# A change to a kernel

A Trainium2 kernel in Tile. Each change is traced through the code before it is run; then its result is given, and at the end why.

## The inputs

From the reference program:

~~~python
D_MODEL = 1024
BATCH = 1
SEQ = 1024
DEPTH = 1
DEC_BATCH = 8
DEC_SEQ = 1
PAST_LEN = 4096
PAGE_SIZE = 128
GLA_HEADS = 4
GLA_DK = 64
GLA_DV = 128
GLA_GATE_RANK = 16
GLA_GATE_NORM = 16.0
GLA_CHUNK = 64
MLA_HEADS = 4
MLA_NOPE = 128
MLA_ROPE = 64
MLA_V = 128
MLA_Q_RANK = 256
MLA_KV_RANK = 128
ROPE_THETA = 10000.0
Q_BLOCK = 128
MLA_SCALE = 1.0 / math.sqrt(MLA_NOPE + MLA_ROPE)
D_FF = 2816
EPS = 1e-6
GLA_WIDTH = GLA_HEADS * GLA_DV
MLA_WIDTH = MLA_HEADS * MLA_V
MIX_WIDTH = GLA_WIDTH + MLA_WIDTH
IN_SPLITS = (GLA_HEADS * GLA_DK, GLA_HEADS * GLA_DK, GLA_WIDTH, GLA_WIDTH, GLA_GATE_RANK,
             MLA_Q_RANK, MLA_KV_RANK, MLA_ROPE)
IN_WIDTH = sum(IN_SPLITS)
kernel_name = "hymba_gla_mla_macaron_step"
_first_inputs = setup_inputs
_narrow_inputs = setup_inputs
~~~

The reference program's inputs, by name, type and shape:

~~~text
x_prompt: float32 [1, 1024, 1024]
x_sample: float32 [8, 1, 1024]
cache_kv: float32 [1, 320, 128, 128]
cache_pe: float32 [1, 320, 128, 64]
state_gla: float32 [1, 8, 4, 64, 128]
page_table: int32 [8, 32]
ffn1_norm_w: float32 [1, 1024]
ffn1_w_gate: float32 [1, 1024, 2816]
ffn1_w_up: float32 [1, 1024, 2816]
ffn1_w_down: float32 [1, 2816, 1024]
mix_norm_w: float32 [1, 1024]
w_in: float32 [1, 1024, 2000]
gla_w_a_up: float32 [1, 16, 256]
gla_b_a: float32 [1, 256]
gla_norm_w: float32 [1, 128]
mla_q_norm_w: float32 [1, 256]
mla_w_uq: float32 [1, 256, 768]
mla_kv_norm_w: float32 [1, 128]
mla_w_uk: float32 [1, 128, 4, 128]
mla_w_uv: float32 [1, 128, 4, 128]
w_out: float32 [1, 1024, 1024]
ffn2_norm_w: float32 [1, 1024]
ffn2_w_gate: float32 [1, 1024, 2816]
ffn2_w_up: float32 [1, 1024, 2816]
ffn2_w_down: float32 [1, 2816, 1024]
final_norm_w: float32 [1024]
~~~

## The kernel

This version passes the check below. Parts that the changes do not touch are left out, as marked.

~~~python
import math
from contextlib import ExitStack
import numpy as np
import concourse.bass as bass
import concourse.tile as tile
from concourse import mybir
from concourse._compat import with_exitstack
F32 = mybir.dt.float32
F32R = mybir.dt.float32r
BF = mybir.dt.bfloat16
I32 = mybir.dt.int32
U8 = mybir.dt.uint8
AF = mybir.ActivationFunctionType
OP = mybir.AluOpType
AX = mybir.AxisListType
PSUM = bass.MemoryType.PSUM
DRAM = bass.MemoryType.DRAM
P = 128
D = 1024
KD = D // P
SEQ = 1024
NS = 8
T = SEQ + NS
BL = 260
# ... lines 25 to 27 left out
NP = FF // P // 2
# ... lines 29 to 31 left out
PAST = 4096
NPOOL = 320
NEG = -1.0e30
COL_Q, COL_K, COL_V, COL_G, COL_A, COL_CQ, COL_CKV, COL_KPE = 0, 256, 512, 1024, 1536, 1552, 1808, 1936
# ... lines 36 to 63 left out
def hybrid_step(ctx: ExitStack, tc: tile.TileContext, I, O, C):
    nc = tc.nc
    V, S, PE, GP = nc.vector, nc.scalar, nc.tensor, nc.gpsimd
    ld = nc.sync
    def pool(name, bufs=1, **kw):
# ... lines 69 to 74 left out
    def split(out_h, out_l, src, eng=V):
        S.activation(out_h, src, AF.Copy)
        eng.tensor_sub(out_l, src, out_h)
    def mm3(ps, pairs):
        n = 3 * len(pairs)
        i = 0
        for wh, wl, xh, xl in pairs:
            for w_, x_ in ((wh, xh), (wh, xl), (wl, xh)):
                PE.matmul(ps, w_, x_, start=i == 0, stop=i == n - 1)
                i += 1
    const = ctx.enter_context(tc.tile_pool(name="const", bufs=1))
    dram = ctx.enter_context(tc.tile_pool(name="dram", bufs=1, space=DRAM))
    ident = const.tile([P, P], F32, name="ident")
# ... lines 88 to 103 left out
    def sumsq(acc, sqp, src, m, n, eng=None):
# ... lines 105 to 111 left out
        ps = rbank()
# ... lines 113 to 120 left out
    def spread_all(R, r, sqp, L, scale=1.0):
# ... lines 122 to 128 left out
    def rstd(R, acc, sqp, s, inv_n, scale=1.0):
# ... lines 130 to 133 left out
    def spread(r, sqp, ps, n, scale=1.0):
# ... lines 135 to 139 left out
        raw = rawp.tile([P, KD, P], F32, name="raw", tag="raw")
# ... lines 141 to 145 left out
    N = [(cs.stop - cs.start) // 2 for cs in CH]
# ... lines 147 to 157 left out
                h, l = [pl.tile([P, 4, n], F32R, name=f"b{z}{i}", bufs=1) for z in "hl"]
# ... lines 159 to 178 left out
    def left_blocks(w, p, plain=False):
        raw = []
        for j in range(2):
            t = rawp.tile([P, 4, 2 * P], F32, name="raw", tag="raw")
# ... lines 183 to 195 left out
        s1, s2, s4 = [cr.tile([P, 4, P], F32, name="sl", tag="sl", bufs=3) for _ in range(3)]
# ... lines 197 to 212 left out
                p = pab.tile([P, 512], F32, name="pp", tag="pp")[:, :n]
# ... lines 214 to 234 left out
                p = pab.tile([P, 512], F32, name="pp", tag="pp")[:, :n]
# ... lines 236 to 238 left out
    def first_steps(wg, wu, B, k0, loaded, between=None):
# ... lines 240 to 250 left out
    KG = [list(range(k, min(k + 2, NP))) for k in range(0, NP, 2)]
    NT = N[0] + N[1]
# ... lines 253 to 263 left out
    def gate_up(wg, wu, B, k0, start, loaded):
        steps = [(p, (0, 1)) for p in range(k0, NP)] + [(p, (1,)) for p in range(k0)]
# ... lines 266 to 290 left out
    def down(Q, order, U, x, each, last_split):
# ... lines 292 to 295 left out
        def make(b, g):
            _, place, how = plan[b]
# ... lines 298 to 300 left out
        def load(b, g):
            i, place, _ = plan[b]
# ... lines 303 to 306 left out
            raw = rawp.tile([P, 2, NT], F32, name="traw", tag="raw")[:, :k]
# ... lines 308 to 316 left out
        steps = [(b, g) for b in range(7) for g in order]
        ahead = load(*steps[0])
        for n, (b, g) in enumerate(steps):
            i = plan[b][0]
            th, tl, ah, al = ahead
            if g == order[0]:
                c0b = [pab.tile([P, 512], F32, name="pp", tag="pp") for _ in range(2)]
                c1b = [pab.tile([P, 512], F32, name="pp", tag="pp") for _ in range(4)]
                bank = [[c0b[m // 2][:, m % 2 * 256:m % 2 * 256 + 256] for m in range(4)], [t[:, :N[1]] for t in c1b]]
# ... lines 326 to 329 left out
            for m in range(4):
                ms = slice(m * P, m * P + P)
                for kk in range(len(KG[g])):
                    first, last = g == order[0] and kk == 0, g == order[-1] and kk == len(KG[g]) - 1
# ... lines 334 to 369 left out
    rw_cm, rawp = pool("raw", 4, side="right")
# ... lines 371 to 377 left out
    tiles = [(t * P, P, I["x_prompt"][0, t * P:(t + 1) * P, :]) for t in range(8)] + [(SEQ, NS, I["x_sample"][:, 0, :])]
    xin = [xp.tile([P, D], F32, name=f"xin{i}", bufs=1) for i in range(9)]
    def fetch_x(i, t):
        n, src = tiles[i][1:]
# ... lines 382 to 403 left out
    def natural(c, q, ts):
        dgs = [token_factor(i, c) for i in ts]
        for hf in range(2):
            for i, dg in zip(ts, dgs):
# ... lines 408 to 416 left out
                for h in range(2):
                    a, e = max(o, h * N[c]), min(o + n, (h + 1) * N[c])
                    if a < e:
                        w_ = nw1[:, 4 * hf:4 * hf + 4].rearrange("p (m o) -> p m o", o=1).to_broadcast([P, 4, e - a])
# ... lines 421 to 446 left out
    def order(k0):
# ... lines 448 to 508 left out
        S.activation(hi, x, AF.Copy, scale=nwm[:, m:m + 1])
# ... lines 510 to 532 left out
        for _ in range(2 if b < 6 else 8):
# ... lines 534 to 558 left out
    for t_ in (qpp, qlp):
        GP.memset(t_, 0.0)
# ... lines 561 to 566 left out
    bb = gp.tile([P, 2, T], F32, name="bb")
    vn = gp.tile([P, 8, 512], F32, name="vn")
    psX_cm, psx = pool("psX", 1, space=PSUM)
    ps_cm, ps = pool("psA", 3, space=PSUM)
    psG_cm, psg = pool("psG", 2, space=PSUM)
    def bank(name="ps"):
        return ps.tile([P, 512], F32, name=name, tag="ps")
    rbank = bank
# ... lines 575 to 579 left out
    def win_weights(src):
        with tc.high_priority(offset=AHEAD):
            return (*wtile(src), src.shape[1])
    def win_tile(src, evict, wt=None, blocks=BLKS3):
        if wt is None:
            wt = win_weights(src)
        h, l, n = wt
        for s in blocks:
            p = mbank()[:, :s.stop - s.start]
            xh, xl = xparts(s)
            mm3(p[:n], [(h[:, k, :n], l[:, k, :n], xh[:, k], xl[:, k]) for k in range(KD)])
            with tc.high_priority(offset=AHEAD):
# ... lines 592 to 600 left out
    wt = [win_weights(w_in[:, c:c + P]) for c in (COL_CKV, COL_CQ)]
    for blocks in (BLKS[:2], BLKS[2:]):
# ... lines 603 to 605 left out
        for w_, ev in zip(wt, (ev_ckv, ev_cq(0))):
            win_tile(None, ev, w_, blocks)
    win_tile(w_in[:, COL_CQ + P:COL_CQ + 2 * P], ev_cq(1), blocks=BLKS)
    raw = rawp.tile([P, KD, P], F32, name="raw", tag="raw")
    ld.dma_start(raw[:, :, :64], w_in[:, COL_KPE:COL_KPE + 64].rearrange("(k p) f -> p k f", p=P))
    ld.dma_start(raw[:, :, 64:80], w_in[:, COL_A:COL_A + 16].rearrange("(k p) f -> p k f", p=P))
    wh = wp.tile([P, KD, P], F32R, name="wh", tag="wh")
    wl = wp.tile([P, KD, P], F32R, name="wl", tag="wl")
    with tc.high_priority(offset=AHEAD):
        split(wh[:, :, :80], wl[:, :, :80], raw[:, :, :80])
# ... lines 616 to 622 left out
    def ev_ka(p, s):
        n = s.stop - s.start
        V.tensor_mul(kraw[:, s], p[:64], R[:64, s])
        al = pr.tile([P, BL], F32, name="al", tag="al", bufs=1)
        V.tensor_mul(al[64:80, :n], p[64:80], R[64:80, s])
        for t in range(2):
            z = bank()
            PE.matmul(z[:, :n], wau[64:80, t * P:(t + 1) * P], al[64:80, :n], start=True, stop=True)
            a_ = le[:, t, s]
            V.tensor_scalar(a_, z[:, :n], ba[:, t:t + 1], None, op0=OP.add)
            V.tensor_scalar(bb[:, t, s], a_, 0.0, None, op0=OP.min)
            V.scalar_tensor_tensor(a_, bb[:, t, s], 2.0, a_, op0=OP.mult, op1=OP.subtract)
    win_tile(None, ev_ka, (wh, wl, 80), BLKS)
    S.activation(le, le, AF.Exp)
    S.activation(le, le, AF.Ln, bias=1.0)
    V.tensor_sub(bb, bb, le)
    for t in range(2):
        for c in range(8):
            cs = slice(c * P, (c + 1) * P)
            V.tensor_tensor_scan(bb[:, t, cs], ones, bb[:, t, cs], 0.0, op0=OP.mult, op1=OP.add)
    def store_tokens(src, w, s0, n, dst, keep=None):
        p = bank()
        PE.transpose(p[:n, :w], src[:w, s0:s0 + n], ident[:w, :w])
        o = keep if keep is not None else pr.tile([P, P], F32, name="o_", tag="o_")
        V.tensor_copy(o[:n, :w], p[:n, :w])
# ... lines 648 to 655 stand in the diff
        sw = pool_.tile([P, W], F32, name="sw", tag="sw", bufs=1)[:, :L]
        for r in range(0, n, 64):
            S.activation(sw[r:r + 32], src[r + 32:r + 64], AF.Copy)
            S.activation(sw[r + 32:r + 64], src[r:r + 32], AF.Copy)
        V.tensor_mul(sw[:n], sw[:n], sin)
        V.tensor_mul(dst, src, cos)
        V.tensor_add(dst, dst, sw[:n])
    lat = ckv
    kp = pr.tile([64, T], F32, name="kp", tag="kp", bufs=1)
    for s in BLKS:
        n = s.stop - s.start
        acc = pr.tile([P, BL], F32, name="acc", tag="acc")
        sumsq(acc, pr, ckv[:, s], 0, n)
        Rk = pr.tile([P, BL], F32, name="Rk", tag="Rk")
        rstd(Rk[:, :n], acc, pr, s, 1.0 / 128)
        acc = pr.tile([P, BL], F32, name="acc", tag="acc")
        for m in range(2):
            sumsq(acc, pr, cq[:, m, s], m, n)
        Rq = pr.tile([P, BL], F32, name="Rk", tag="Rk")
        rstd(Rq[:, :n], acc, pr, s, 1.0 / 256, scale=MLA_SCALE)
        V.scalar_tensor_tensor(lat[:, s], ckv[:, s], kvw[:, :1], Rk[:, :n], op0=OP.mult, op1=OP.mult)
        for m in range(2):
            V.scalar_tensor_tensor(cq[:, m, s], cq[:, m, s], qw[:, m:m + 1], Rq[:, :n], op0=OP.mult, op1=OP.mult)
    for s in BLKS:
        rope(pr, "ropew", kp[:, s], kraw[:, s], 64, s)
    latd = dram.tile([P, SEQ], F32, name="latd")
    kpd = dram.tile([64, SEQ], F32, name="kpd")
    ld.dma_start(latd, lat[:, :SEQ])
    qnd = dram.tile([P, 2, SEQ], F32, name="qnd")
    ld.dma_start(qnd, cq[:, :, :SEQ])
    ld.dma_start(kpd, kp[:, :SEQ])
    V.tensor_copy(lat_s, lat[:, SEQ:])
    V.tensor_copy(kp_s, kp[:64, SEQ:])
# ... lines 689 to 691 left out
    store_tokens(lat, P, SEQ, NS, O["new_kv_sample"][0, :, 0, :], keep=latn_s)
    store_tokens(kp, 64, SEQ, NS, O["new_pe_sample"][0, :, 0, :])
    w_uq, w_uk, w_uv = I["mla_w_uq"][0], I["mla_w_uk"][0], I["mla_w_uv"][0]
    wq = pr.tile([P, 2, 6, P], F32, name="wq", bufs=1)
    for k in range(2):
        src = w_uq[k * P:(k + 1) * P].rearrange("p (h d) -> p h d", h=4)
# ... lines 698 to 700 left out
    ld.dma_start(uk, w_uk)
    ss = slice(SEQ, T)
    qs_n = pr.tile([P, 6, NS], F32, name="qs_n", bufs=1)
    qrs = pr.tile([P, 2, NS], F32, name="qrs", bufs=1)
    p = bank().rearrange("p (h x) -> p h x", h=8)
# ... lines 706 to 709 left out
    for t in range(2):
        rope(pr, "ropew", qrs[:, t], qs_n[:, 4 + t], P, ss)
        for hh in range(2):
            a = slice(64 * hh, 64 * hh + 64)
            V.tensor_copy(qpp[:64, :, 2 * t + hh], qrs[a, t])
    for h in range(4):
        p = bank()
        PE.transpose(p[:, :P], uk[:, h], ident)
# ... lines 718 to 721 left out
    for t in range(2):
        win_tile(w_in[:, COL_Q + t * P:COL_Q + (t + 1) * P],
                 lambda p, s, t=t: V.scalar_tensor_tensor(q2[:, t, s], p, 0.125, R[:, s], op0=OP.mult, op1=OP.mult))
# ... lines 725 to 733 left out
    for t_ in qts + [qd] + sds + sts:
        GP.memset(t_, 0.0)
    J = 4
    NU = PAST // (P * J)
# ... lines 738 to 740 left out
    kb = const.tile([P, NU], I32, name="kb")
    ld.dma_start(kb, C["keybase"])
    idx = const.tile([P, NU, NS], I32, name="idx")
    for u in range(NU):
        V.tensor_scalar(idx[:, u], pt, P // J, None, op0=OP.mult)
# ... lines 746 to 752 left out
    def halves(ap, s):
        v_ = ap.rearrange("p t (n two s) -> p t n two s", two=2, s=s)
        return v_[:, :, :, 0, :], v_[:, :, :, 1, :]
    def levels(qr, st):
        hs = slice(qr * 256, qr * 256 + 256)
        B_, K_, Q_ = bb[:, :, hs], k2[:, :, hs], q2[:, :, hs]
        for li, sz in enumerate((64, 32, 16, 8, 4, 2, 1)):
# ... lines 760 to 776 left out
            for hh in range(2):
                pp = slice(64 * hh, 64 * hh + 64)
# ... lines 779 to 793 left out
        for t in range(2):
            for hh in range(2):
                pp = slice(64 * hh, 64 * hh + 64)
# ... lines 797 to 801 left out
    def gla_norm(src, n, gk, tag="on"):
        ss = gk.tile([P, 8], F32, name="gss", tag="gss")
        on = gk.tile([P, 4, P], F32, name="on", tag=tag, bufs=1)
# ... lines 805 to 818 left out
    def chunks(qr):
# ... lines 820 to 823 left out
        S.activation(qe, B_, AF.Exp, scale=1.0 / 16)
# ... lines 825 to 830 left out
        S.activation(ke, ke, AF.Exp, scale=1.0 / 16)
        (GP if qr < 2 else V).tensor_mul(ke, ke, k2[:, :, hs].rearrange("p t (c i) -> p t c i", i=P))
        for c in range(2):
            ch = qr * 2 + c
            cs = slice(c * P, (c + 1) * P)
            po = bank().rearrange("p (h v) -> p h v", h=4)
            for t in range(2):
# ... lines 838 to 847 left out
                for hh in range(2):
                    pp, vs = slice(64 * hh, 64 * hh + 64), slice(hh * P, (hh + 1) * P)
# ... lines 850 to 857 left out
    for c in range(2):
        vw = []
        for kg in range(2):
            raw = rawp.tile([P, 4, 256], F32, name="vraw", tag="raw")
# ... lines 862 to 868 left out
        for t in range(9):
# ... lines 870 to 874 left out
            for k in range(KD):
                h, l = vw[k // 4]
                for x_, w_ in ((xh, h), (xl, h), (xh, l)):
                    PE.matmul(p[:n, :256], x_[:, k], w_[:, k % 4, :], start=i == 0, stop=i == 3 * KD - 1)
                    i += 1
            cs = slice(c * 256, (c + 1) * 256)
            if t < 8:
                with tc.high_priority(offset=AHEAD):
                    S.activation(vn[:, t, cs], p[:, :256], AF.Copy, scale=rtok[:, t:t + 1])
            else:
                vs_ = gk.tile([NS, 256], F32, name="vs_", tag="on", bufs=NON)
                S.activation(vs_, p[:n, :256], AF.Copy, scale=rtok[:n, t:t + 1])
                ld.dma_start(vsd[:, cs], vs_)
    chunks(0)
    G = []
# ... lines 890 to 894 left out
    def gate(h):
        if h < 3:
            g = gk.tile([P, T], F32, name="G", tag="G", bufs=3)
            G.append({s.start: g[:, s] for s in BLKS3})
        else:
            G.append({s.start: gk.tile([P, 512], F32, name="G3", tag=t, bufs=b)[:, :s.stop - s.start]
# ... lines 901 to 908 left out
    S.activation(sm, bb[:, :, SEQ:], AF.Exp, scale=1.0 / 16)
    osn = gk.tile([P, 4, NS], F32, name="osn", bufs=1)
    for t in range(2):
        qp = gk.tile([P, NS, 2], F32, name="qp", tag="qp")
        GP.memset(qp, 0.0)
        for hh in range(2):
            pp = slice(64 * hh, 64 * hh + 64)
            V.tensor_copy(qp[pp, :, hh], q2[pp, t, SEQ:])
        po_ = bank().rearrange("p (b x) -> p b x", x=2)
        for b0 in range(0, NS, 4):
# ... lines 919 to 922 left out
            for hh in range(2):
                src = vsd[b0:b0 + 4, (2 * t + hh) * P:(2 * t + hh + 1) * P]
                ld.dma_start(vb[64 * hh:64 * hh + 64], src.rearrange("(o b) v -> o b v", o=1).to_broadcast([64, 4, P]))
            for b in range(4):
                k_ = k2[:, t, SEQ + b0 + b:SEQ + b0 + b + 1]
                V.tensor_scalar_mul(vb[:, b], vb[:, b], k_)
                V.scalar_tensor_tensor(S0[:, b], S0[:, b], sm[:, t, b0 + b:b0 + b + 1], vb[:, b], op0=OP.mult, op1=OP.add)
# ... lines 930 to 932 left out
    p = bank().rearrange("p (h v) -> p h v", h=4)
    for h in range(4):
        PE.transpose(p[:NS, h], osn[:, h], ident)
    p = gla_norm(p, NS, gk)
    S.activation(Y[:, :, SEQ:], p[:, :, :NS], AF.Copy, scale=gw[:, :1])
# ... lines 938 to 943 left out
    chunks(3)
    gate(3)
    gate_out()
    early_raw = []
    for srcs in ([qnd[:, 0]], [qnd[:, 1]], [latd], [kpd, kpd]):
        raw = rawp.tile([P, SEQ], F32, name="raw", tag="raw")
        w = P // len(srcs)
        for i, src in enumerate(srcs):
            ld.dma_start(raw[i * w:(i + 1) * w], src)
        early_raw.append(raw)
    close(wp_cm)
    close(x_cm)
    close(psW_cm)
    psD_cm, psd = pool("psD", 2, space=PSUM, side="right")
    def dbank(name="pd"):
        return psd.tile([P, 512], F32, name=name, tag="pd")
    ym_cm, ymp = pool("ymla", side="right")
    ym_h = ymp.tile([P, 4, T], F32R, name="ym_h")
# ... lines 962 to 969 stand in the diff
    qbp = ep.tile([P, NS, 2, 32], F32, name="qbp", bufs=1)
    dpT = ep.tile([P, J, 4, 32], F32, name="dpT", bufs=1)
    for t_ in (qbl, qbp, dpT):
        GP.memset(t_, 0.0)
    for dst, src, nb in ((qbl, qlp, 4), (qbp, qpp, 2)):
        for cb in range(nb):
            for a in range(4):
# ... lines 977 to 1083 stand in the diff
    close(ps_cm)
    close(psX_cm)
    ps_cm, ps = pool("psA_", 2, space=PSUM)
    psB_cm, psc = pool("psB", 3, space=PSUM)
    psO_cm, pso = pool("psO", 1, space=PSUM)
    qn_cm, qnp = pool("qn")
    qn_h = qnp.tile([P, 2, SEQ], F32R, name="qn_h")
    qn_l = qnp.tile([P, 2, SEQ], F32R, name="qn_l")
    lat_h = qnp.tile([P, SEQ], F32R, name="lat_h")
    lat_l = qnp.tile([P, SEQ], F32R, name="lat_l")
    kp_h = qnp.tile([P, SEQ], F32R, name="kp_h")
    kp_l = qnp.tile([P, SEQ], F32R, name="kp_l")
    a_cm, ap_ = pool("attn", 2)
    for h_, l_, raw in zip((qn_h[:, 0], qn_h[:, 1], lat_h, kp_h), (qn_l[:, 0], qn_l[:, 1], lat_l, kp_l), early_raw):
        split(h_, l_, raw)
    causal = ap_.tile([P, P], F32, name="causal", bufs=1)
    ld.dma_start(causal, C["causal"])
    identb = ap_.tile([P, P], BF, name="identb", bufs=1)
    causalb = ap_.tile([P, P], BF, name="causalb", bufs=1)
    V.tensor_copy(identb, ident)
    V.tensor_copy(causalb, causal)
    QB = [slice(256 * m, 256 * m + 256) for m in range(4)]
    def uq_tile(srcs):
        raw = ap_.tile([P, 2, P], F32, name="uqr", tag="uqr", bufs=1)
        o = 0
        for src in srcs:
            n = src.shape[1]
            ld.dma_start(raw[:, :, o:o + n], src.rearrange("(k p) f -> p k f", p=P))
            o += n
        h = ap_.tile([P, 2, P], F32R, name="uqh", tag="uqh", bufs=1)
# ... lines 1114 to 1237 stand in the diff
    close(psO_cm)
    close(psB_cm)
    close(ps_cm)
    close(psD_cm)
    psW_cm, psw = pool("psW_", 2, space=PSUM, side="right")
    ps_cm, pab = pool("ps_", 6, space=PSUM)
    qp_cm, qp = pool("q_")
    cb_cm, cb0 = pool("blocks0_")
    xt_cm, xtp = pool("xT_")
    yg_cm, ygp = pool("yg_", side="right")
    wp_cm, wp = pool("wp_", 2, side="right")
    rbank = wbank
    yg_h = ygp.tile([P, 4, T], F32R, name="yg_h")
    yg_l = ygp.tile([P, 4, T], F32R, name="yg_l")
    x2d = [dram.tile([P, KD, 2 * N[c]], F32, name=f"x2d{c}") for c in range(2)]
    Rc = [xtp.tile([P, 520], F32, name=f"Rc{c}") for c in range(2)]
    for h in range(4):
        raw = rawp.tile([P, SEQ], F32, name="yraw", tag="raw")
        i, o = ((2, 0), (2, 256), (2, 512), (2, 768))[h]
        GP.tensor_copy(raw[:1, :1], f32(ym_h[:1, i, o:o + 1]))
        ld.dma_start(raw, ygs[:, h, :SEQ])
        split(yg_h[:, h, :SEQ], yg_l[:, h, :SEQ], raw)
    raw = rawp.tile([P, 4, NS], F32, name="yrs", tag="raw")
    ld.dma_start(raw, ygs[:, :, SEQ:])
    split(yg_h[:, :, SEQ:], yg_l[:, :, SEQ:], raw)
    def two(ap):
        return ap.rearrange("p (h t) -> p h t", h=2)
    def project(c):
        n = N[c]
        q4 = [halved(new_q()) for _ in range(2)]
        acc = xtp.tile([P, 520], F32, name="acc", tag="acc", bufs=1)
        for m in range(KD):
            with tc.high_priority(offset=AHEAD):
                wt = wtile(I["w_out"][0][:, m * P:(m + 1) * P])
            x = q4[m // 4][:, m % 4, :, :n]
            ld.dma_start(x, two(xsp[:, m, CH[c]]))
            for hs in ([slice(0, 2)] if c == 0 else [slice(0, 1), slice(1, 2)]):
                w_ = (hs.stop - hs.start) * n
                g = slice(CH[c].start + hs.start * n, CH[c].start + hs.stop * n)
                p = pbank()[:, :w_]
                mm3(p, [(wt[0][:, 4 + k], wt[1][:, 4 + k], ym_h[:, k, g], ym_l[:, k, g]) for k in range(4)]
                    + [(wt[0][:, k], wt[1][:, k], yg_h[:, k, g], yg_l[:, k, g]) for k in range(4)])
                xs = x[:, hs]
                pv = p.rearrange("p (h t) -> p h t", t=n)
                with tc.high_priority(offset=AHEAD):
# ... lines 1283 to 1286 left out
                else:
                    sq = wp.tile([P, 512], F32, name="sq", tag="sq", bufs=2)[:, :w_].rearrange("p (h t) -> p h t", t=n)
# ... lines 1289 to 1294 left out
        for m in range(KD):
            x = q4[m // 4][:, m % 4, :, :n]
            V.scalar_tensor_tensor(x, x, nw2[:, m:m + 1], two(Rc[c][:, :2 * n]), op0=OP.mult, op1=OP.mult)
# ... lines 1298 to 1311 left out
    def start2(i):
        nonlocal qa_cm, dn_cm, dn
        if i == NP:
# ... lines 1315 to 1317 left out
            quarter(Q2, qa, I["ffn2_w_down"][0], "a11", order(K2))
# ... lines 1319 to 1338 left out
    def half(c, t, hf, bank):
        n, o, _ = tokens_of(c, t)
# ... lines 1341 to 1344 left out
    def factor(a, b, r):
        V.tensor_add(r, a, b)
        V.tensor_scalar(r, r, 1.0 / D, EPS, op0=OP.mult, op1=OP.add)
        GP.tensor_tensor(r, r, mhalf[:r.shape[0], :1], op=OP.pow)
    def final(c, t):
# ... lines 1350 to 1352 left out
        pts = [half(c, t, hf, wbank) for hf in range(2)]
# ... lines 1354 to 1370 left out
    def final_first():
        pts, y0 = [], []
        def stats(i):
# ... lines 1374 to 1376 left out
            y0.append(tlp.tile([P, 512], F32, name=f"y0{i}", bufs=1))
# ... lines 1378 to 1380 left out
        for i, (c, t) in enumerate(ends):
            if i + 1 < len(ends):
                stats(i + 1)
            n, _, dst = tokens_of(c, t)
# ... lines 1385 to 1389 left out
    ready = [(0, 0), (0, 1), (1, 4), (1, 5)]
    def each2(b, g):
        if b in (4, 5):
            if left:
                c, m = left.pop(0)
                raw = rawp.tile([P, 2, 520], F32, name="xraw", tag="raw")[:, :, :2 * N[c]]
# ... lines 1396 to 1427 left out
def kernel(**inputs):
# ... lines 1429 to 1434 left out
    arrays, I, O, C = {}, {}, {}, {}
    for name in _INS:
        a = _np.ascontiguousarray(inputs[name])
        arrays[f"in_{name}_dram"] = a
        I[name] = nc.dram_tensor(f"in_{name}_dram", a.shape, _mybir.dt.from_np(a.dtype), kind="ExternalInput").ap()
# ... lines 1440 to 1443 left out
    for i, (name, shape) in enumerate(_OUTS):
# ... lines 1445 to 1449 left out
~~~

## The check

Each version is built for the chip and then run in the instruction-level simulator with its race detector on. The run must end, and the outputs must be finite and agree with the reference within bounds. A version can fail by a data race, a semaphore race, a deadlock, NaN or inf, wrong values, a read of memory that it has not written, or a refusal by the build. The simulator fills memory that was never written with NaN and refuses most reads of bytes that still belong to an earlier tile. Tile gives a tile its slot at its first write; tiles of one tag take their slots in the order in which the code first writes them, while other ready work may be reordered; a deadlock over slots is found when the kernel is built.

## Change 1, to the kernel above

~~~diff
--- before.py
+++ after.py
@@ -648,8 +648,8 @@
         ld.dma_start(dst, o[:n, :w])
     def rope(pool_, tag, dst, src, n, s):
         L = s.stop - s.start
-        W = 512 if tag == "pp" else BL
-        w = pool_.tile([P, 2 * W], F32, name="ropew", tag=tag, bufs=3 if tag == "pp" else 1)
+        W = 512 if tag == "raw" else BL
+        w = rawp.tile([P, 2 * W], F32, name="ropew", tag="raw") if tag == "raw" else pool_.tile([P, 2 * W], F32, name="ropew", tag=tag, bufs=1)
         cos, sin = w[:n, :L], w[:n, W:W + L]
         ld.dma_start(cos, C["cos"][:n, s])
         ld.dma_start(sin, C["sin"][:n, s])
@@ -962,8 +962,6 @@
     ym_l = ymp.tile([P, 4, T], F32R, name="ym_l")
     e_cm, ep = pool("dec", 2, side="right")
     oT = ep.tile([P, NS, 4], F32, name="oT", bufs=1)
-    uv = ep.tile([P, 4, P], F32, name="uv", bufs=1)
-    ld.dma_start(uv, w_uv)
     dsel = ep.tile([P, 272], F32, name="dsel", bufs=1)
     ld.dma_start(dsel, C["dsel"])
     qbl = ep.tile([P, NS, 4, 32], F32, name="qbl", bufs=1)
@@ -977,107 +975,122 @@
                 S.activation(dst[32 * a:32 * a + 32, :, cb, 4 * a:4 * a + 4], src[32 * cb:32 * cb + 32, :, :4], AF.Copy)
     grp = {}
     ready = {}
-    def prepare(g, u):
-        kvs, kts, pts = [], [], []
+    def fetch(g, u):
+        got = []
         for b2 in range(2):
-            kvt = ep.tile([P, 2, J, P], F32, name="kvt", tag="kvt", bufs=3)
-            pet = ep.tile([P, 2, J, 64], F32, name="pet", tag="pet", bufs=3)
+            kvt = ep.tile([P, 2, J, P], F32, name="kvt", tag="kvt", bufs=4)
+            pet = ep.tile([P, 2, J, 64], F32, name="pet", tag="pet", bufs=2)
             for bi in range(2):
                 b = 4 * g + 2 * b2 + bi
                 off = bass.IndirectOffsetOnAxis(ap=idx[:, u, b:b + 1], axis=0)
                 for t_, rows in ((kvt[:, bi], kv_rows), (pet[:, bi], pe_rows)):
                     GP.indirect_dma_start(out=t_.rearrange("p j c -> p (j c)"), out_offset=None, in_=rows, in_offset=off)
-            kT = ep.tile([P, 2, J, P], F32, name="kT", tag="kT", bufs=2)
-            V.transpose(kT.rearrange("p b j c -> p (b j c)"), kvt.rearrange("p b j c -> p (b j c)"))
-            peT = ep.tile([P, 2, J, 64], F32, name="peT", tag="peT", bufs=2)
-            V.transpose(peT.rearrange("p b j c -> p (b j c)"), pet.rearrange("p b j c -> p (b j c)"))
-            for bi in range(2):
-                kvs.append(kvt[:, bi])
-                kts.append(kT[:, bi])
-                pts.append(peT[:, bi])
-        ready[g, u] = kvs, kts, pts
+            got.append((kvt, pet))
+        ready[g, u] = got, []
+    def turn(g, u, i):
+        got, out = ready[g, u]
+        src = got[i // 2][i % 2]
+        t_ = ep.tile(list(src.shape), F32, name=("kT", "peT")[i % 2], tag=("kT", "peT")[i % 2], bufs=2)
+        V.transpose(t_.rearrange("p b j c -> p (b j c)"), src.rearrange("p b j c -> p (b j c)"))
+        out.append(t_)
     def softmax(g, u, sc, n, pout):
         stat = grp[g][0]
         V.tensor_reduce(stat[:, 0, u:u + 1], sc[:, :n], AX.X, OP.max, negate=True)
         S.activation(pout[:, :n], sc[:, :n], AF.Exp, bias=stat[:, 0, u:u + 1], accum_out=stat[:, 1, u:u + 1])
     rows = [slice(32 * bi, 32 * bi + 32) for bi in range(4)]
-    def dec_unit(g, u):
+    live = {}
+    def dec_scores(g, u):
         if u == 0:
-            grp[g] = (ep.tile([P, 3, NU + 1], F32, name="stat", tag="stat"), ep.tile([P, NU + 1, P], F32, name="oc", tag="oc", bufs=1))
-        oc = grp[g][1]
-        kvs, kts, pts = ready.pop((g, u))
+            grp[g] = [ep.tile([P, 3, NU + 1], F32, name="stat", tag="stat"), None]
+        got, out = ready.pop((g, u))
         d = dbank("dsc")
-        sc, pTp, po = d[:, :P], d[:, P:384], d[:, 384:]
-        steps = [(qbl, kts, cb) for cb in range(4)] + [(qbp, pts, cb) for cb in range(2)]
-        for n, (q_, k_, cb) in enumerate(steps):
+        sc = d[:, :P]
+        live[g, u] = d, [got[bi // 2][0][:, bi % 2] for bi in range(4)]
+        steps = [(qbl, 0, cb) for cb in range(4)] + [(qbp, 1, cb) for cb in range(2)]
+        for n, (q_, i, cb) in enumerate(steps):
             for bi in range(4):
-                PE.matmul(sc[rows[bi]].rearrange("p (j k) -> p j k", j=J), q_[:, 4 * g + bi, cb], k_[bi][:, :, 32 * cb:32 * cb + 32],
-                          start=n == 0, stop=n == 5)
+                PE.matmul(sc[rows[bi]].rearrange("p (j k) -> p j k", j=J), q_[:, 4 * g + bi, cb],
+                          out[2 * (bi // 2) + i][:, bi % 2, :, 32 * cb:32 * cb + 32], start=n == 0, stop=n == 5)
+    def dec_softmax(g, u):
         pp = ep.tile([P, P], F32, name="dpp", tag="dpp")
-        softmax(g, u, sc, P, pp)
+        softmax(g, u, live[g, u][0][:, :P], P, pp)
+        live[g, u] += (pp,)
+    def dec_turn(g, u):
+        d, _, pp = live[g, u]
+        pTp = d[:, P:384]
         for j in range(J):
             for a in range(4):
                 PE.matmul(pTp[rows[a], 64 * j:64 * j + 64], pp[:, 32 * j:32 * j + 32], dsel[:, 64 * a:64 * a + 64], start=True, stop=True)
         S.activation(dpT.rearrange("p j t r -> p (j t) r")[:, :, :16], pTp.rearrange("p (x r) -> p x r", r=16), AF.Copy)
+    def dec_values(g, u):
+        d, kvs, _ = live.pop((g, u))
+        po = d[:, 384:]
+        if u == 0:
+            grp[g][1] = ep.tile([P, NU + 1, P], F32, name="oc", tag="oc", bufs=1)
         for j in range(J):
             for bi in range(4):
                 PE.matmul(po[rows[bi]], dpT[:, j, bi], kvs[bi][:, j], start=j == 0, stop=j == J - 1)
-        S.activation(oc[:, u], po, AF.Copy)
-    def dec_combine(g):
+        S.activation(grp[g][1][:, u], po, AF.Copy)
+    def dec_own(g):
         stat, oc = grp[g]
         p = dbank()
         for bi in range(4):
             b = 4 * g + bi
             PE.matmul(p[rows[bi], :NS], qlp[:, b], lat_s, start=True, stop=False)
             PE.matmul(p[rows[bi], :NS], qpp[:64, b], kp_s, start=False, stop=True)
+        yield
         sn = ep.tile([P, NS], F32, name="sn", tag="sn")
         V.tensor_add(sn, p[:, :NS], newmask[:, g * NS:(g + 1) * NS])
         pn = ep.tile([P, NS], F32, name="pn", tag="pn")
         softmax(g, NU, sn, NS, pn)
+        yield
         p = dbank()
         PE.transpose(p[:NS, :P], pn, ident)
         pnT = ep.tile([NS, P], F32, name="pnT", tag="pnT", bufs=1)
         V.tensor_copy(pnT, p[:NS, :P])
+        yield
         p = dbank()
         PE.matmul(p[:, :P], pnT, latn_s, start=True, stop=True)
         V.tensor_copy(oc[:, NU], p[:, :P])
+        yield
+    def dec_combine(g):
+        stat, oc = grp[g]
         cx = [ep.tile([P, 32], F32, name=f"cx{i}", tag=f"cx{i}", bufs=1) for i in range(4)]
         for t_ in cx[::2]:
             V.memset(t_, 0.0)
         V.tensor_reduce(cx[0][:, 0:1], stat[:, 0, :], AX.X, OP.min)
         V.transpose(cx[1], cx[0])
+        yield
         V.tensor_reduce(cx[2][:, 16:20], cx[1][:, :16].rearrange("p (a h) -> p h a", h=4), AX.X, OP.min)
         V.tensor_copy(cx[2][:, :16].rearrange("p (a h) -> p a h", h=4),
                       cx[2][:, 16:20].rearrange("p (o h) -> p o h", o=1).to_broadcast([P, 4, 4]))
         V.transpose(cx[3], cx[2])
+        yield
         S.activation(stat[:, 2, :], stat[:, 0, :], AF.Exp, bias=cx[3][:, 0:1], scale=-1.0)
+        yield
         V.tensor_mul(stat[:, 1, :], stat[:, 1, :], stat[:, 2, :])
         V.tensor_reduce(cx[2][:, 20:21], stat[:, 1, :], AX.X, OP.add)
+        yield
         om = ep.tile([P, P], F32, name="om", tag="om", bufs=1)
         V.tensor_scalar_mul(om, oc[:, 0], stat[:, 2, 0:1])
         for u in range(1, NU + 1):
             V.scalar_tensor_tensor(om, oc[:, u], stat[:, 2, u:u + 1], om, op0=OP.mult, op1=OP.add)
+            if u % 3 == 0:
+                yield
         lr = ep.tile([P, P], F32, name="lr", tag="lr", bufs=1)
         V.tensor_scalar_mul(lr, ones, cx[2][:, 20:21])
+        yield
         p = dbank()
         PE.matmul(p[:, :16], om, dsel[:, 256:], start=True, stop=True)
         PE.matmul(p[:, 16:32], lr, dsel[:, 256:], start=True, stop=True)
+        yield
         V.reciprocal(cx[0][:, :16], p[:, 16:32])
         V.tensor_mul(oT[:, 4 * g:4 * g + 4].rearrange("p b r -> p (b r)"), p[:, :16], cx[0][:, :16])
     for h in range(4):
         t, hh = h // 2, h % 2
         ld.dma_start(O["new_gla_prompt"][0, 0, h], sds[t][64 * hh:64 * hh + 64, hh * P:(hh + 1) * P])
     units = [(g, u) for g in range(2) for u in range(NU)]
-    def decode(n):
-        for _ in range(min(n, len(units))):
-            g, u = units.pop(0)
-            dec_unit(g, u)
-            if units:
-                prepare(*units[0])
-            if u == NU - 1:
-                dec_combine(g)
-    prepare(*units[0])
-    decode(2)
+    fetch(*units[0])
     close(gw_cm)
     close(g_cm)
     close(psG_cm)
@@ -1114,124 +1127,253 @@
         l = ap_.tile([P, 2, P], F32R, name="uql", tag="uql", bufs=1)
         split(h, l, raw)
         return h, l
-    pend = None
-    for t in range(2):
-        hs2 = slice(2 * t, 2 * t + 2)
-        wt = uq_tile([w_uq[:, (2 * t + hh) * 192 + P:(2 * t + hh) * 192 + 192] for hh in range(2)])
-        qs = [ap_.tile([P, SEQ], F32R, name=f"qs{hh}", tag=f"qs{hh}", bufs=1) for hh in range(2)]
-        for s in (slice(0, 512), slice(512, SEQ)):
-            p = bank()
-            mm3(p, [(wt[0][:, k], wt[1][:, k], qn_h[:, k, s], qn_l[:, k, s]) for k in range(2)])
-            qpr = ap_.tile([P, 512], F32, name="qpr", tag="qpr", bufs=1)
-            rope(ap_, "pp", qpr, p, P, s)
-            for hh in range(2):
-                a, c = slice(64 * hh, 64 * hh + 64), slice(64 - 64 * hh, 128 - 64 * hh)
-                S.activation(qs[hh][a, s], qpr[a], AF.Copy)
-                V.tensor_sub(qs[hh][c, s], qpr[a], qs[hh][a, s])
-        if pend:
-            outputs(*pend)
-            pend = None
-        v_h = ap_.tile([P, 8, 256], F32R, name="v_h", tag="v_h", bufs=1)
-        v_l = ap_.tile([P, 8, 256], F32R, name="v_l", tag="v_l", bufs=1)
-        uv_h = ap_.tile([P, 256], F32R, name="uv_h", tag="uv_h", bufs=1)
-        uv_l = ap_.tile([P, 256], F32R, name="uv_l", tag="uv_l", bufs=1)
-        split(uv_h, uv_l, uv[:, hs2].rearrange("p h d -> p (h d)"))
-        for j in range(8):
-            js = slice(j * P, (j + 1) * P)
-            p = bank()[:, :256]
-            PE.matmul(p, lat_h[:, js], uv_h, start=True, stop=False)
-            PE.matmul(p, lat_l[:, js], uv_h, start=False, stop=False)
-            PE.matmul(p, lat_h[:, js], uv_l, start=False, stop=True)
-            split(v_h[:, j], v_l[:, j], p)
+    traced = tc.nc.cur_bb.bb.instructions
+    first = len(traced)
+    W, UK, UV, Qm = {}, {}, {}, {}
+    qs_ = [ap_.tile([P, SEQ], F32R, name=f"qs{hh}", bufs=1) for hh in range(2)]
+    v_h, v_l = [ap_.tile([P, 8, 256], F32R, name=f"v_{z}", bufs=1) for z in "hl"]
+    k_h, k_l = [ap_.tile([P, SEQ], F32R, name=f"k_{z}", bufs=1) for z in "hl"]
+    slack = []
+    def tick():
+        for _ in range(2):
+            if slack and next(slack[0], slack) is slack:
+                slack.pop(0)
+    def load_uk(h):
+        ukr = ap_.tile([P, P], F32, name="ukr", tag="ukr", bufs=1)
+        ld.dma_start(ukr, w_uk[:, h])
+        UK[h] = [ap_.tile([P, P], F32R, name=f"uk_{z}", tag=f"uk_{z}", bufs=1) for z in "hl"]
+        split(*UK[h], ukr)
+    def load_uv(t):
+        uvr = rawp.tile([P, 2, P], F32, name="uvr", tag="raw")
+        ld.dma_start(uvr, w_uv[:, 2 * t:2 * t + 2])
+        UV[t] = [ap_.tile([P, 256], F32R, name=f"uv_{z}", tag=f"uv_{z}", bufs=1) for z in "hl"]
+        split(*UV[t], uvr.rearrange("p h d -> p (h d)"))
+    def load_uq(h):
+        W[h] = uq_tile([w_uq[:, h * 192:h * 192 + P]])
+    def load_uqr(t):
+        W["r", t] = uq_tile([w_uq[:, (2 * t + hh) * 192 + P:(2 * t + hh) * 192 + 192] for hh in range(2)])
+    def rotary(t, b):
+        s, wt, qs = slice(512 * b, 512 * b + 512), W["r", t], qs_
+        p = bank()
+        mm3(p, [(wt[0][:, k], wt[1][:, k], qn_h[:, k, s], qn_l[:, k, s]) for k in range(2)])
+        qpr = ap_.tile([P, 512], F32, name="qpr", tag="qpr", bufs=1)
+        rope(ap_, "raw", qpr, p, P, s)
         for hh in range(2):
-            h = 2 * t + hh
-            wt = uq_tile([w_uq[:, h * 192:h * 192 + P]])
-            uk_h = ap_.tile([P, P], F32R, name="uk_h", tag="uk_h", bufs=1)
-            uk_l = ap_.tile([P, P], F32R, name="uk_l", tag="uk_l", bufs=1)
-            ukr = ap_.tile([P, P], F32, name="ukr", tag="ukr", bufs=1)
-            ld.dma_start(ukr, w_uk[:, h])
-            split(uk_h, uk_l, ukr)
-            k_h = ap_.tile([P, SEQ], F32R, name="k_h", tag="k_h", bufs=1)
-            k_l = ap_.tile([P, SEQ], F32R, name="k_l", tag="k_l", bufs=1)
-            for b in range(2):
-                s = slice(b * 512, b * 512 + 512)
-                p = bank()
-                mm3(p, [(uk_h, uk_l, lat_h[:, s], lat_l[:, s])])
-                split(k_h[:, s], k_l[:, s], p)
-            def scores(m):
-                s = QB[m]
-                p = bank()[:, :256]
-                mm3(p, [(wt[0][:, k], wt[1][:, k], qn_h[:, k, s], qn_l[:, k, s]) for k in range(2)])
-                q_h = ap_.tile([P, 256], F32R, name="q_h", tag="q_h")
-                q_l = ap_.tile([P, 256], F32R, name="q_l", tag="q_l")
-                split(q_h, q_l, p)
-                prs = []
-                for qi in range(2):
-                    i = 2 * m + qi
-                    ql, qg = slice(qi * P, (qi + 1) * P), slice(i * P, (i + 1) * P)
-                    keys = (i + 1) * P
-                    mx = ap_.tile([P, 8], F32, name="mx", tag="mx", bufs=4)
-                    pp = ap_.tile([P, SEQ], F32, name="pp", tag="pp", bufs=3)
-                    parts = []
-                    for c, k0 in enumerate(range(0, keys, 512)):
-                        n = min(512, max(256, keys - k0))
-                        ks = slice(k0, k0 + n)
-                        diag = k0 <= i * P < k0 + 512
-                        sc = psc.tile([P, 512], F32, name="sc", tag="sc")
-                        PE.matmul(sc[:, :n], q_h[:, ql], k_h[:, ks], start=True, stop=False)
-                        PE.matmul(sc[:, :n], q_h[:, ql], k_l[:, ks], start=False, stop=False)
-                        PE.matmul(sc[:, :n], q_l[:, ql], k_h[:, ks], start=False, stop=False)
-                        PE.matmul(sc[:, :n], qs[hh][:, qg], kp_h[:, ks], start=False, stop=False)
-                        PE.matmul(sc[:, :n], qs[hh][:, qg], kp_l[:, ks], start=False, stop=not diag)
-                        if diag:
-                            PE.matmul(sc[:, i * P - k0:i * P - k0 + P], identb, causalb, start=False, stop=True)
-                        n = min(512, keys - k0)
-                        V.tensor_reduce(mx[:, c:c + 1], sc[:, :n], AX.X, OP.max, negate=True)
-                        parts.append((sc, k0, n))
-                    bias = mx[:, 0:1]
-                    if len(parts) == 2:
-                        V.tensor_tensor(mx[:, 2:3], mx[:, 0:1], mx[:, 1:2], op=OP.min)
-                        bias = mx[:, 2:3]
-                    for c, (sc, k0, n) in enumerate(parts):
-                        S.activation(pp[:, k0:k0 + n], sc[:, :n], AF.Exp, bias=bias, accum_out=mx[:, 3 + c:4 + c])
-                    tot = mx[:, 3:4]
-                    if len(parts) == 2:
-                        V.tensor_add(mx[:, 5:6], mx[:, 3:4], mx[:, 4:5])
-                        tot = mx[:, 5:6]
-                    V.reciprocal(mx[:, 6:7], tot)
-                    V.tensor_scalar_mul(pp[:, :keys], pp[:, :keys], mx[:, 6:7])
-                    if qi == 0:
-                        V.memset(pp[:, keys:keys + P], 0.0)
-                    prs.append(pp)
-                return prs
-            def outputs(m, prs, h, hh, v_h, v_l):
-                nk = 2 * m + 2
-                pts = []
-                for j in range(0, nk, 2):
-                    pT_h = ap_.tile([P, 2, 256], F32R, name="pT_h", tag="pT_h", bufs=3)
-                    pT_l = ap_.tile([P, 2, 256], F32R, name="pT_l", tag="pT_l", bufs=3)
-                    p = bank().rearrange("p (j q) -> p j q", j=2)
-                    for jj in range(2):
-                        for qi in range(2):
-                            PE.transpose(p[:, jj, qi * P:(qi + 1) * P], prs[qi][:, (j + jj) * P:(j + jj + 1) * P], ident)
-                    with tc.high_priority(offset=100):
-                        split(pT_h, pT_l, p)
-                    pts += [(pT_h[:, 0], pT_l[:, 0]), (pT_h[:, 1], pT_l[:, 1])]
-                p = pso.tile([P, 512], F32, name="po", tag="po")[:, :256]
-                vs = slice(hh * P, (hh + 1) * P)
-                mm3(p, [(v_h[:, j, vs], v_l[:, j, vs], *pts[j]) for j in range(nk)])
-                split(ym_h[:, h, m * 256:(m + 1) * 256], ym_l[:, h, m * 256:(m + 1) * 256], p)
-            for m in range(4):
-                prs = scores(m)
-                if pend:
-                    outputs(*pend)
-                pend = (m, prs, h, hh, v_h, v_l)
-                decode(1)
-    outputs(*pend)
+            a, c = slice(64 * hh, 64 * hh + 64), slice(64 - 64 * hh, 128 - 64 * hh)
+            S.activation(qs[hh][a, s], qpr[a], AF.Copy)
+            V.tensor_sub(qs[hh][c, s], qpr[a], qs[hh][a, s])
+    def values(t, j):
+        js, (uv_h, uv_l) = slice(j * P, (j + 1) * P), UV[t]
+        p = bank()[:, :256]
+        for i, (l_, r_) in enumerate(((lat_h, uv_h), (lat_l, uv_h), (lat_h, uv_l))):
+            PE.matmul(p, l_[:, js], r_, start=i == 0, stop=i == 2)
+        split(v_h[:, j], v_l[:, j], p)
+    def keys(h, b):
+        s = slice(b * 512, b * 512 + 512)
+        p = bank()
+        mm3(p, [(*UK[h], lat_h[:, s], lat_l[:, s])])
+        split(k_h[:, s], k_l[:, s], p)
+    def queries(h, m):
+        p = bank()[:, :256]
+        wt, s = W[h], QB[m]
+        mm3(p, [(wt[0][:, k], wt[1][:, k], qn_h[:, k, s], qn_l[:, k, s]) for k in range(2)])
+        Qm[h, m] = [ap_.tile([P, 256], F32R, name=f"q_{z}", tag=f"q_{z}") for z in "hl"]
+        split(*Qm[h, m], p)
+    def scores(h, m, qi):
+        (q_h, q_l), qs = Qm[h, m], qs_[h % 2]
+        i = 2 * m + qi
+        ql, qg, keys_ = slice(qi * P, (qi + 1) * P), slice(i * P, (i + 1) * P), (i + 1) * P
+        parts = []
+        for k0 in range(0, keys_, 512):
+            n = min(512, max(256, keys_ - k0))
+            ks = slice(k0, k0 + n)
+            diag = k0 <= i * P < k0 + 512
+            sc = psc.tile([P, 512], F32, name="sc", tag="sc")
+            PE.matmul(sc[:, :n], q_h[:, ql], k_h[:, ks], start=True, stop=False)
+            PE.matmul(sc[:, :n], q_h[:, ql], k_l[:, ks], start=False, stop=False)
+            PE.matmul(sc[:, :n], q_l[:, ql], k_h[:, ks], start=False, stop=False)
+            PE.matmul(sc[:, :n], qs[:, qg], kp_h[:, ks], start=False, stop=False)
+            PE.matmul(sc[:, :n], qs[:, qg], kp_l[:, ks], start=False, stop=not diag)
+            if diag:
+                PE.matmul(sc[:, i * P - k0:i * P - k0 + P], identb, causalb, start=False, stop=True)
+            parts.append((sc, min(512, keys_ - k0)))
+        return parts, ap_.tile([P, 8], F32, name="mx", tag="mx", bufs=4)
+    def maximum(parts, mx):
+        for c, (sc, n) in enumerate(parts):
+            V.tensor_reduce(mx[:, c:c + 1], sc[:, :n], AX.X, OP.max, negate=True)
+        if len(parts) == 2:
+            V.tensor_tensor(mx[:, 2:3], mx[:, 0:1], mx[:, 1:2], op=OP.min)
+    def exps(parts, mx, qi):
+        pps = []
+        for c, (sc, n) in enumerate(parts):
+            pp = ap_.tile([P, 512], F32, name="pp", tag="pp", bufs=6)
+            bias = mx[:, 2:3] if len(parts) == 2 else mx[:, 0:1]
+            S.activation(pp[:, :n], sc[:, :n], AF.Exp, bias=bias, accum_out=mx[:, 3 + c:4 + c])
+            pps.append((pp, n))
+        if qi == 0:
+            V.memset(pp[:, n:n + P], 0.0)
+        return pps
+    def factor(parts, mx):
+        tot = mx[:, 3:4]
+        if len(parts) == 2:
+            V.tensor_add(mx[:, 5:6], mx[:, 3:4], mx[:, 4:5])
+            tot = mx[:, 5:6]
+        V.reciprocal(mx[:, 6:7], tot)
+    def scale(pps, mx):
+        for pp, n in pps:
+            S.activation(pp[:, :n], pp[:, :n], AF.Copy, scale=mx[:, 6:7])
+    class Values:
+        def __init__(self, h, m, prs):
+            self.h, self.m, self.prs, self.n = h, m, prs, m + 1
+            self.ps, self.pts, self.po = {}, {}, None
+        def turn(self, j):
+            if j < self.n:
+                p = self.ps[j] = bank().rearrange("p (j q) -> p j q", j=2)
+                for jj in range(2):
+                    for qi in range(2):
+                        k = (2 * j + jj) * P
+                        PE.transpose(p[:, jj, qi * P:(qi + 1) * P], self.prs[qi][k // 512][0][:, k % 512:k % 512 + P], ident)
+        def part(self, j):
+            if j < self.n:
+                t = self.pts[j] = [ap_.tile([P, 2, 256], F32R, name=f"pT_{z}", tag=f"pT_{z}", bufs=3) for z in "hl"]
+                split(*t, self.ps[j])
+        def product(self, j):
+            if j >= self.n:
+                return
+            if j == 0:
+                self.po = pso.tile([P, 512], F32, name="po", tag="po")[:, :256]
+            vs = slice((self.h % 2) * P, (self.h % 2 + 1) * P)
+            pt_h, pt_l = self.pts[j]
+            for jj in range(2):
+                k = 2 * j + jj
+                for i, (w_, x_) in enumerate(((v_h, pt_h), (v_h, pt_l), (v_l, pt_h))):
+                    PE.matmul(self.po, w_[:, k, vs], x_[:, jj], start=k + i == 0, stop=k == 2 * self.n - 1 and i == 2)
+        def out(self):
+            s = slice(self.m * 256, (self.m + 1) * 256)
+            split(ym_h[:, self.h, s], ym_l[:, self.h, s], self.po)
+    load_uqr(0)
+    rotary(0, 0)
+    load_uk(0)
+    keys(0, 0)
+    load_uv(0)
+    values(0, 0)
+    values(0, 1)
+    rotary(0, 1)
+    load_uq(0)
+    queries(0, 0)
+    for i in range(4):
+        turn(*units[0], i)
+    steps = [(h, m) for h in range(4) for m in range(4)]
+    old = None
+    for i, (h, m) in enumerate(steps):
+        g, u = units[i]
+        after = units[i + 1] if i + 1 < len(units) else None
+        new = steps[i + 1] if i + 1 < len(steps) else None
+        if after:
+            fetch(*after)
+        s0 = scores(h, m, 0)
+        dec_scores(g, u)
+        maximum(*s0)
+        if m == 3 and h < 3:
+            load_uk(h + 1)
+            if h == 1:
+                load_uqr(1)
+                load_uv(1)
+            else:
+                load_uq(h + 1)
+        pr0 = exps(*s0, 0)
+        dec_softmax(g, u)
+        tick()
+        if after:
+            turn(*after, 0)
+        s1 = scores(h, m, 1)
+        maximum(*s1)
+        factor(*s0)
+        if old:
+            old.turn(0)
+            old.turn(1)
+            old.part(0)
+            old.part(1)
+        tick()
+        dec_turn(g, u)
+        pr1 = exps(*s1, 1)
+        if after:
+            turn(*after, 1)
+        tick()
+        if m == 3 and h == 1:
+            rotary(1, 0)
+        if old:
+            old.product(0)
+            old.turn(2)
+            old.part(2)
+        scale(pr0, s0[1])
+        factor(*s1)
+        tick()
+        if i and h % 2 == 0:
+            values(h // 2, 2 * m)
+        if after:
+            turn(*after, 2)
+        if old:
+            old.product(1)
+            old.turn(3)
+            old.part(3)
+        if u == 0:
+            while slack:
+                tick()
+        dec_values(g, u)
+        tick()
+        scale(pr1, s1[1])
+        if i and h % 2 == 0:
+            values(h // 2, 2 * m + 1)
+        if m == 1:
+            keys(h, 1)
+        if m == 3 and h < 3:
+            keys(h + 1, 0)
+            if h == 1:
+                rotary(1, 1)
+                load_uq(2)
+        if after:
+            turn(*after, 3)
+        if old:
+            old.product(2)
+        tick()
+        if new:
+            queries(*new)
+        if old:
+            old.product(3)
+            old.out()
+        old = Values(h, m, (pr0, pr1))
+        if u == NU - 4:
+            slack.append(dec_own(g))
+        if u == NU - 1:
+            slack.append(dec_combine(g))
+    old.turn(0)
+    old.turn(1)
+    old.part(0)
+    old.part(1)
+    tick()
+    for j in range(4):
+        old.product(j)
+        old.turn(j + 2)
+        tick()
+        old.part(j + 2)
+        tick()
+    old.out()
+    while slack:
+        tick()
+    uv = rawp.tile([P, 4, P], F32, name="uvr", tag="raw")
+    ld.dma_start(uv, w_uv)
     for h in range(4):
         p = dbank()
         PE.matmul(p[:, :NS], uv[:, h], oT[:, :, h], start=True, stop=True)
         split(ym_h[:, h, SEQ:], ym_l[:, h, SEQ:], p[:, :NS])
+    last = {}
+    for ins in list(traced[first:]):
+        if ins.engine in (mybir.EngineType.PE, mybir.EngineType.Activation, mybir.EngineType.DVE):
+            if ins.engine in last:
+                tc.add_manual_dep(ins, last[ins.engine].name, mybir.DependencyInfo(
+                    mybir.DependencyClass.NoSync, mybir.DependencyReason.DATA), reason="in the order of the text")
+            last[ins.engine] = ins
     close(a_cm)
     close(qn_cm)
     close(e_cm)
~~~

### Trace

1. Hunks in order.
   - `rope`: the `"pp"` case becomes `"raw"`. Its 1024-column table tile comes from `rawp`, and `"ropew"` keeps `bufs=1`.
   - `ep`: the `uv` tile and its load leave.
   - Decode: `prepare` becomes `fetch` and `turn`, with `kvt` at 4 slots and `pet` at 2. `dec_unit` becomes four functions with `live`. `dec_own` and `dec_combine` become generators, and `oc` is created in `dec_values`. Only `fetch(*units[0])` remains early.
   - Attention: `qs_`, `v_h/v_l` and `k_h/k_l` are single tiles rewritten in place. `pp` is `[P, 512]` with 6 slots. A 16-step interleaved loop follows, `uv` is loaded into `rawp`, and a NoSync chain puts PE, Activation and DVE in text order.

2. Space. `kvt` is 2·4·128·4 = 4096 bytes, so one more slot adds 4096. One `pet` slot less removes 2048 and `uv` removes 2048, a net of 0. In `ap_`, tag `pp` was 3·4096 and is now 6·2048, both 12288. The rope tile of 4096 bytes equals `[P, KD, P]` in tag `raw`. PSUM pools remain 2+3+1+2 = 8 banks.

3. `fetch` and `turn`. Can text order starve a slot? Unit 0 is fetched early and its four `turn` calls stand before the loop, so both `pet` slots are free at step 0, where `fetch(unit 1)` takes them. `kvt` then holds units 0 and 1, which is 4 slots. At step 1 the fetch of unit 2 needs unit 0's slots, whose last reader is `dec_values(0,0)` in step 0. `kT` and `peT` have 2 slots: `turn(*after, 0)` stands after `dec_scores(g, u)`, the last reader of the previous pair. `out` is kT0, peT0, kT1, peT1, and `out[2 * (bi // 2) + i]` picks the right one. At i=15 `after` is None.

4. Decode bank `d`. It is held from `dec_scores` to `dec_values`. Its scores, `pTp` and `po` follow one another, so a later start flag clearing bits over a bank × quadrant (the Trainium skill, PSUM page) meets only finished groups. PE work placed between uses other banks. `slack` advances only `slack[0]`, so at most one further `pd` bank is live. A `dec_own` bank held over a yield plus the next `d` makes 2 of 2, and its reader in text order does not need a third bank.

5. `oc` has one slot. Does group 1 ask for it before group 0 lets go? `dec_combine(0)` is appended after step 7. In step 8 `if u == 0: while slack: tick()` stands before `dec_values(1,0)`, whose first write takes the slot. All readers of the old `oc` precede it. `dec_own(0)` is appended after step 4, when `grp[0][1]` already exists, so its unpacking gets a tile. It writes column `NU` before `dec_combine` reads it, since the list is in order. Group 1 has u=4 at step 12, and the last `while slack` drains before `oT` is read.

6. PSUM tag `ps`, 2 slots. `old.turn(0)` and `old.turn(1)` fill both, and the two `part` calls read them before any other `bank()`. Every later user (`turn(2)`, `turn(3)`, `values`, `keys`, `queries`, `rotary`) has its readers behind it before any other `bank()`. `sc` has 3 slots. With m=2, `s0` takes 2, `exps(*s0, 0)` reads them, then `s1` takes 2. `po` has one: `old.out()` ends it before the next step's `product(0)`.

7. Tag `pp`, 6 slots, tightest at m=3. `old` (m=2) holds 4 (640 and 768 keys, two tiles each), and `pr0` takes 2, making 6. `exps(*s1, 1)` wants 2 more. `old.turn(0)` and `old.turn(1)` read k = 0..3·128, all in tile 0 of each row block, so both tile 0s are free by then. `scale` of each ran in the step before. This closes exactly, and it is the narrowest count. `pT` has 3: parts 0 and 1 are live, product(0) precedes part(2), and product(1) precedes part(3), in the tail as well. `q_h` has 2 slots and `mx` 4, both enough.

8. Weights with one slot. `load_uq(0)` follows `rotary(0, 1)`, the last reader of `W["r", 0]`. At (0,3) `load_uq(1)` follows `queries(0,3)`, which stood in step (0,2). At (1,3) the order is `load_uqr(1)`, `rotary(1,0)`, `rotary(1,1)`, `load_uq(2)`, `queries(2,0)`. `load_uk(h+1)` at m=3 follows `keys(h,1)` at m=1. `UV[1]` at (1,3) follows `values(0,7)` at (0,3).

9. `v_h` rewritten in place: is the t=0 half still needed when t=1 is written? In step 8, `old` is Values(1,3). `old.product(0)` reads k=0,1, then `values(1, 0)` writes block 0. `old.product(1)` reads k=2,3, then `values(1, 1)` writes block 1. Products 2 and 3 read blocks 4 to 7, untouched until steps 10 and 11. Forward reads: Values(2,1) needs blocks 2 and 3, written in step (2,1) and read in (2,2). The first trip holds too: blocks 0 and 1 come before the loop, blocks 2 and 3 at i=1.

10. `k_h` and `qs_`. m=2 reads `ks` 512:768, written by `keys(h,1)` at m=1. `keys(h+1,0)` and both rotary calls of t=1 stand after the score matmuls of (1,3). At m=0, n=256 lies within `keys(h,0)`.

11. Values. `exps` zeroes `pp[:, n:n+P]`: for i=0,2,4,6 the last tile has n=128,384,128,384, so the zeros fit in 512 and cover the extra transposed block. `factor` follows the accumulator outputs, and `scale` precedes the transposes. `product` starts only at `k + i == 0` and stops at the last k with i=2, in one bank nothing else writes.

12. Rope with tag `"raw"`: both tables are loaded into disjoint halves, and the four `early_raw` slots were read by the splits before. Final `uv` is written by `ld.dma_start(uv, w_uv)` before its matmuls.

13. The chain: `add_manual_dep(ins, last[...].name, ...)` points from the later to the earlier instruction, in the direction in which `issue_after` adds its edge. It agrees with data dependences, and steps 3 to 8 found no slot whose release stands later in the text than its next first write. The Trainium skill's VectorE page warns that the DRAIN does not protect a same-engine read after write. Those dependences are still recorded from the tile accesses, and the new edge is an addition. How the builder merges both kinds on one pair is not shown.

14. Weighing. No fault was met. The riskiest new access is `values(1, 0)` overwriting `v_h` under the old head, closed by `old.product(0)` standing before it. The narrowest slot count is `pp`, closed by `old.turn(1)` before `exps(*s1, 1)`. The forecast is that the check is passed, with a slot deadlock as the remaining risk.

Verdict before the run: it passes the check (chance of passing: 77 in 100).

### Result

The version passed the check. It also gave the right result on a Trainium2 chip.

## Why change 1 passed

A near version deadlocked:

~~~text
DeadlockException: Deadlock detected!
Tile pet_14152 (needed by I-14158, InstDMACopy from kernel.py::987) is waiting for a slot of tag 'pet' (without tag= or offset=, a tile's tag is its name) of pool 'dec' (bufs=2); all of that tag's slots are held by pet_13907, pet_14138.
Tile oc_14074 (needed by I-14091, InstActivation from kernel.py::1033) is waiting for a slot of tag 'oc' (without tag= or offset=, a tile's tag is its name) of pool 'dec' (bufs=1); all of that tag's slots are held by oc_12408.
[cut]
~~~

From that version to this one:

~~~diff
--- before.py
+++ after.py
@@ -1032,5 +1032,5 @@
                 PE.matmul(po[rows[bi]], dpT[:, j, bi], kvs[bi][:, j], start=j == 0, stop=j == J - 1)
         S.activation(grp[g][1][:, u], po, AF.Copy)
-    def dec_combine(g):
+    def dec_own(g):
         stat, oc = grp[g]
         p = dbank()
@@ -1054,4 +1054,6 @@
         V.tensor_copy(oc[:, NU], p[:, :P])
         yield
+    def dec_combine(g):
+        stat, oc = grp[g]
         cx = [ep.tile([P, 32], F32, name=f"cx{i}", tag=f"cx{i}", bufs=1) for i in range(4)]
         for t_ in cx[::2]:
@@ -1134,6 +1136,7 @@
     slack = []
     def tick():
-        if slack and next(slack[0], slack) is slack:
-            slack.pop(0)
+        for _ in range(2):
+            if slack and next(slack[0], slack) is slack:
+                slack.pop(0)
     def load_uk(h):
         ukr = ap_.tile([P, P], F32, name="ukr", tag="ukr", bufs=1)
@@ -1315,4 +1318,7 @@
             old.turn(3)
             old.part(3)
+        if u == 0:
+            while slack:
+                tick()
         dec_values(g, u)
         tick()
@@ -1338,4 +1344,6 @@
             old.out()
         old = Values(h, m, (pr0, pr1))
+        if u == NU - 4:
+            slack.append(dec_own(g))
         if u == NU - 1:
             slack.append(dec_combine(g))
~~~

The easiest place to break is tag `oc`, with one slot. `dec_values(1, 0)` first writes group 1's tile, so no read of group 0's tile may depend on work that stands behind that write in an order that the NoSync chain fixes per engine.

`NU` is 4096/512 = 8. `dec_combine(0)` is appended after step 7 and last reads `oc` in its seventh segment. Step 8 has four `tick()` calls before `dec_values`. At two advances each, eight segments are done, and `while slack: tick()` finishes the ninth.

The near version had one generator, appended after step 7, and one advance per `tick()`. Its four advances ended at the yield after `V.tensor_copy(oc[:, NU], p[:, :P])`; the reads in the `om` loop came after the new tile's first write. The message says this: `oc_14074`, needed by I-14091, an Activation, waits while `oc_12408` holds the slot. The release needs the `om` reads on DVE. They take `stat[:, 2, :]`, which an Activation instruction writes that stands later in the text, so the chain holds it behind I-14091. The `pet` wait is likely a consequence, since `turn` also sits in the DVE order.

The deciding rule, one slot and a first write in text order before the old tile's last reads, where those reads depend on work that the chain holds behind that write, comes from the message and the code's chain. By count the drain alone would clear `oc`. The doubled tick would clear it only together with the split into `dec_own`: without the split, eight advances end before the `om` reads. Neither was run by itself.

The trace in hindsight. Step 5 decided it: it asked whether group 1 takes the `oc` slot before group 0 lets go, and closed it with `while slack: tick()` before `dec_values`. It did not count segments: two advances per tick already put the last `oc` read, segment seven, before that write.



The step 13 doubt about how the builder merges a NoSync edge with a recorded dependence is settled for this program only: it built, ran clean and was right on the chip. The exact fits in step 7 (`pp`, six slots) and step 3 (`pet`, two slots) also held. No step leaned on left-out lines.

To carry over. When deferred work is spread over ticks and engines are chained in text order, count the segments run before the next first write of each one-slot tag, and check that the old tile's last reader is among them.
